# A change to a kernel

A Trainium2 kernel in raw Bass. Each change is traced through the code before it is run; then its result is given, and at the end why.

## The inputs

From the reference program:

~~~python
D_MODEL = 1024
BATCH = 1
SEQ = 256
DEPTH = 1
HG_HEADS = 4
HG_DK = 128
HG_DV = 128
HG_KEY_WIDTH = HG_HEADS * HG_DK
HG_WIDTH = HG_HEADS * HG_DV
HG_CHUNK = 64
MB_HEADS = 8
MB_DH = 64
MB_WIDTH = MB_HEADS * MB_DH
MB_BLOCK = 256
MB_TOPK = 3
MB_QCHUNK = 16
REL_BUCKETS = 32
REL_MAX_DIST = 128
N_GROUPS = 4
EXPERTS_PER_GROUP = 8
N_EXPERTS = N_GROUPS * EXPERTS_PER_GROUP
TOP_K = 2
EXPERT_HIDDEN = 512
MOE_BLOCK = 128
DN_ALPHA = (2.0 * DEPTH) ** 0.25
DN_BETA = (8.0 * DEPTH) ** -0.25
NORM_EPS = 1e-5
IN_SIZES = (HG_KEY_WIDTH, HG_KEY_WIDTH, HG_WIDTH, HG_WIDTH, MB_WIDTH, MB_WIDTH, MB_WIDTH, D_MODEL, D_MODEL)
IN_COLS = sum(IN_SIZES)
DEPTH_2 = 2
FOX_HEADS = 8
FOX_HEAD_DIM = 64
DIFF_HEADS = 4
DIFF_HEAD_DIM = 64
DIFF_V_DIM = 2 * DIFF_HEAD_DIM
FOX_WIDTH = FOX_HEADS * FOX_HEAD_DIM
DIFF_WIDTH = DIFF_HEADS * DIFF_V_DIM
MIX_WIDTH = FOX_WIDTH + DIFF_WIDTH
D_FF = 2816
Q_BLOCK = 128
ROPE_THETA = 10000.0
FFN_RES_WEIGHT = 0.5
IN_COLS_2 = int(sum(IN_SPLITS))
def setup_inputs(seed=0):
    out = dict(first_inputs(seed))
    for name, value in second_inputs(seed + 1).items():
        if name != "x":
            out[name + "_2"] = value
    return out
def setup_inputs(seed=0):
    import zlib
    import numpy as np
    out = dict(_drawn_inputs(seed))
    spreads = {}
    factors = {'lb_logits': 3.875,
     'hg_norm_g': 2.798,
     'rel_bias': 3.114,
     'b_group': 4.058,
     'b_expert': 4.35,
     'ffn1_norm_2': 4.287,
     'lambda_q1_2': 4.528,
     'diff_subln_2': 17.005,
     'ffn2_norm_2': 5.815,
     'final_norm_2': 7.493,
     'mix_norm_2': 2.973,
     'lambda_q2_2': 3.714,
     'lambda_k2_2': 3.305}
    for name, (base, spread) in spreads.items():
        noise = np.random.default_rng([zlib.crc32(name.encode()), seed]).standard_normal(out[name].shape)
        drawn = base * np.exp(spread * noise) if base else spread * noise
        out[name] = __import__('jax').numpy.asarray(drawn.astype(out[name].dtype))
    for name, factor in factors.items():
        out[name] = (out[name] * factor).astype(out[name].dtype)
    return out
~~~

## The kernel

This version passes the check below. Parts that the changes do not touch are left out, as marked.

~~~python
import math
from contextlib import ExitStack
import numpy as np
import concourse.bass as bass
from concourse import mybir
F32 = mybir.dt.float32
F32R = mybir.dt.float32r
I32 = mybir.dt.int32
ALU = mybir.AluOpType
ACT = mybir.ActivationFunctionType
AX = mybir.AxisListType
P = 128
T = 256
TT = T // P
D = 1024
KB = D // P
# ... lines 17 to 28 left out
LAYERS = 2
D_FF = 2816
# ... lines 31 to 56 left out
CONSTS = {"ident": P, "ones": P, "tri": P, "tri_strict": P, "rot": P, "band": SUB * SUB,
          "blk": P // SUB, "rev_group": GROUPS, "rev_expert": EXPERTS, "bucket": T,
          "lam_init": 2 * LAYERS}
LATE = {"cos": T, "sin": T, "causal": TT * T, "forget": LAYERS * KB * 8}
PARAMS = {"b_in": T_BLOCKS, "lb": 8, "hg_g": 4, "ln1_g": 8, "ln1_b": 8, "ln2_g": 8, "ln2_b": 8,
          "rel": 8, "final": 8, "layers": LAYERS * 29}
LAYER_PARAMS = {"ffn1": 8, "mix": 8, "ffn2": 8, "subln": 1, "lam": 4}
ROWS = {"b_router": ROUTED, "forget": LAYERS * 8}
# ... lines 65 to 76 left out
PAIRS = KB // 2
# ... lines 78 to 97 left out
def program(nc, x_in, first_w, moe_w, layer_w, consts_in, late_in, iota_in, params_in, rows_in, b_v_in, out):
    ctx = ExitStack()
    with ctx:
        def sb(name, shape, dt=F32):
            return ctx.enter_context(nc.sbuf_tensor(name, shape, dt))
        def overlaid(name, shape, before, parts, after):
# ... lines 104 to 107 left out
            if after:
                sb(f"{name}_after", [P, after])
            return first, *later
        sems = {}
        def S(name):
            if name not in sems:
                sems[name] = ctx.enter_context(nc.semaphore(name))
            return sems[name]
# ... lines 116 to 126 left out
        x_t = sb("x_t", [P, KB, T])
        h_t = sb("h_t", [P, KB, T])
        sq = sb("sq", [P, KB, T])
        stat = sb("stat", [P, 4, T])
# ... lines 131 to 143 left out
        area, h_hi, h_lo, hid_hi, hid_lo = overlaid(
            "area", [P, AREA], AREA - SPLIT,
            {"h_hi": (KB, T), "h_lo": (KB, T), "hid_hi": (2, T), "hid_lo": (2, T)}, 0)
# ... lines 147 to 164 left out
        kdec = sq[:, :, :].rearrange("p (r h) t -> p r h t", r=2)
# ... lines 166 to 168 left out
        two = carve({"xs": (KB, ASSIGNED + WIN), "ys": (KB, ASSIGNED + WIN), "mixw_t": (ASSIGNED // P, T),
                     "sg": (4 * WIN,), "hid": (4, WIN)})
        xs, ys, mixw_t = two["xs"], two["ys"], two["mixw_t"]
        before_ys = ys.rearrange("p k n -> p (k n)")
        pick, mixw, mixw_2 = (before_ys[:, TT * ASSIGNED * i:TT * ASSIGNED * (i + 1)]
                              .rearrange("p (j n) -> p j n", j=TT) for i in range(3))
        iota = before_ys[:, 3 * TT * ASSIGNED:3 * TT * ASSIGNED + ASSIGNED]
        ys_tok = area[:, 0:ASSIGNED // P * D].rearrange("p (i n) -> p i n", i=ASSIGNED // P)
        routing = probs[:, 0:2, :, :].rearrange("p r a t -> p (r a t)")
# ... lines 178 to 183 stand in the diff
        ps = [ctx.enter_context(nc.psum_tensor(f"bank{i}", [P, 512], F32)) for i in range(8)]
        ring_full = [S(f"ring_full{i}") for i in range(RING)]
        def const(name, parts=P):
            at, n = c_at[name]
            return consts[0:parts, at:at + n]
        def late(name):
            at, n = late_at[name]
            return three["late"][:, at:at + n]
# ... lines 192 to 197 left out
        def gain(name, b):
            at = l_at[name][0] + b
            return cur[:, at:at + 1]
        def halves(bank):
            return ps[bank][:, :].rearrange("p (a t) -> p a t", a=2)
        def settled(eng):
            eng.sem_inc(S("waits_passed"), 1)
# ... lines 205 to 208 left out
        def _(sp):
            def fill(n, src):
                sp.dma_start(ring[:, n % RING, :], src).then_inc(ring_full[n % RING], 16)
            def slot_of(w, at):
                return w[bass.ds(at, 1)].rearrange("a p n -> (a p) n")
            sp.dma_start(x_t[:], x_in).then_inc(S("x_loaded"), 16)
            for n in range(FIRST_SLOTS + 2 * EXPERT_SLOTS):
                if n == 1:
                    sp.dma_start(params[:], params_in).then_inc(S("params_loaded"), 16)
                    sp.dma_start(rows[:], rows_in).then_inc(S("rows_loaded"), 16)
                    sp.dma_start(b_v, b_v_in).then_inc(S("b_v_loaded"), 16)
                    sp.dma_start(consts[:], consts_in).then_inc(S("consts_loaded"), 16)
                if n >= RING and n < FIRST_SLOTS + RING - LAG:
                    sp.wait_ge(S("slot_used"), n - RING + LAG + 1)
                elif n >= RING:
                    sp.wait_ge(S("logits_done"), 1)
                fill(n, first_w[n] if n < FIRST_SLOTS else moe_w[n - FIRST_SLOTS])
            sp.wait_ge(S("meta_ready"), 1)
            with sp.Fori(0, EXPERTS // 2 - 1) as pair:
                for half in range(2):
                    before = sp.value_load(meta[0:1, bass.ds(2 * EXPERTS + 2 * pair + half + 1, 1)],
                                           min_val=1, max_val=EXPERTS + ASSIGNED // WIN)
                    for i in range(EXPERT_SLOTS):
                        if i == 0:
                            sp.wait_ge(S("down_done"), before)
                        fill(FIRST_SLOTS + EXPERT_SLOTS * half + i,
                             slot_of(moe_w, 2 * EXPERT_SLOTS * (pair + 1) + EXPERT_SLOTS * half + i))
            before = sp.value_load(meta[0:1, 3 * EXPERTS - 1:3 * EXPERTS], min_val=1,
                                   max_val=EXPERTS + ASSIGNED // WIN)
            sp.wait_ge(S("down_done"), before)
            settled(sp)
            for i, place in enumerate(RAW):
                sp.dma_start(ring[:, place, :], layer_w[i]).then_inc(layer_full[i], 16)
            with sp.Fori(0, LAYERS * LAYER_SLOTS // len(RAW) - 1) as g:
                for i, place in enumerate(RAW):
# ... lines 244 to 250 stand in the diff
        def _(pool):
            own = Chain(pool, S("pool_own"))
            pool.memset(probs[:], 0.0).then_inc(S("band_p_zero"), 1)
            pool.memset(sq[:], 0.0).then_inc(S("kdec_zero"), 1)
            own(pool.memset(bias_row[:, T:2 * T], NEG))
            pool.wait_ge(S("bias_row_ready"), 1)
            pool.dma_start(scratch, bias_row).then_inc(S("bias_stored"), 16)
            pool.wait_ge(S("bias_stored"), 16)
# ... lines 259 to 264 left out
            def attention(kind, s0, o0):
                scores, outs = attention_units(kind)
                ends = [last for last, _ in outs]
                for s, (what, c) in enumerate(scores):
                    pool.wait_ge(S("recip_ready"), s0 + s + 1)
                    settled(pool)
# ... lines 271 to 282 left out
            pool.wait_ge(S("router_in"), PAIRS)
            pool.dma_start(iota, iota_in).then_inc(S("iota_loaded"), 16)
            pool.memset(xs[:, :, ASSIGNED:], 0.0).then_inc(S("xs_zero"), 1)
            pool.wait_ge(S("x_updates"), 2 * PAIRS)
            pool.dma_start(three["late"], late_in).then_inc(S("late_loaded"), 16)
            own.restart()
            with pool.Fori(0, LAYERS) as layer:
                def norm_lo(norm):
                    for b in range(KB):
                        pool.wait_ge(S("h_hi_ready"), 3 * KB * layer + KB * (norm - 1) + b + 1)
                        settled(pool)
                        pool.tensor_tensor(h_lo[:, b, :], h_t[:, b, :], h_hi[:, b, :].bitcast(F32), ALU.subtract)\
                            .then_inc(S("h_ready"), 1)
                pool.wait_ge(S("hi_ready"), 2 * LAYER_SLOTS * layer + 1)
                settled(pool)
# ... lines 298 to 307 stand in the diff
            def arrived(n, more=0):
                pe.wait_ge(ring_full[n % RING], 16 * (n // RING + 1) + 16 * more)
                return n % RING
            def sub_product(out_ap, n0, i, moving, **flags):
                n = n0 + i // PER_SLOT
                if i % PER_SLOT == 0:
                    arrived(n)
                at = i % PER_SLOT * P
# ... lines 316 to 319 left out
            def half(bank, i, parts=P):
                return ps[bank][0:parts, i * T:(i + 1) * T]
            def column_sums(bank, src, told, n):
                for b in range(KB):
                    if b % 2 == 0:
                        pe.wait_ge(S(told), PAIRS * (n - 1) + b // 2 + 1)
                        settled(pe)
                    last = pe.matmul(half(bank, 0), ones, src[:, b, :], start=b == 0, stop=b == KB - 1)
                last.then_inc(S("sum_ready"), 1)
# ... lines 329 to 407 left out
            for u, (what, b) in enumerate(projection_units()):
# ... lines 409 to 415 left out
                if what == "t":
                    for side in range(2):
                        first = (b + side) * KB + (V_SLOTS * PER_SLOT if b >= 12 else 0)
                        for k in range(KB):
                            last = sub_product(half(u % 4, side), 0, first + k, x_t[:, k, :],
                                               start=k == 0, stop=k == KB - 1)
                else:
                    slot = arrived(4 + b)
                    for j in range(TT):
                        for k in range(KB):
                            m = pe.matmul(half(u % 4, j), x_t[:, k, j * P:(j + 1) * P],
# ... lines 427 to 444 left out
            def hg_sums():
                pe.wait_ge(S("hg_sq_ready"), 1)
                for h in range(HG_HEADS):
                    last = pe.matmul(half(6 + h // 2, h % 2), ones, sq[:, h, :], start=True, stop=True)
# ... lines 449 to 461 left out
            out_product(16, KB * KB, sq)
            column_sums(0, x_t, "x_updates", 1)
            column_sums(1, sq, "sq_ready", 1)
            for j in range(TT):
                out_ap = ps[2][:, j * ROUTED:(j + 1) * ROUTED]
                for k in range(KB):
# ... lines 468 to 470 left out
                    pe.matmul(out_ap, x_t[:, k, j * P:(j + 1) * P], ring[:, (FIRST_SLOTS - 1) % RING, at:at + ROUTED],
# ... lines 472 to 474 left out
            for j in range(TT):
                for k in range(KB):
                    last = pe.transpose(ps[4 + 2 * j + k // 4][:, k % 4 * P:(k % 4 + 1) * P],
                                        x_t[:, k, j * P:(j + 1) * P], ident)
# ... lines 479 to 513 left out
            with pe.Fori(0, EXPERTS // 2) as pair:
                for odd in range(2):
                    packed = pe.value_load(meta[0:1, bass.ds(3 * EXPERTS + 2 * pair + odd, 1)], min_val=1,
# ... lines 517 to 520 left out
                    def weight(i):
                        at = i % PER_SLOT * P
                        if i % PER_SLOT == 0:
                            arrived(n0 + i // PER_SLOT, pair)
                            settled(pe)
                        return ring[:, (n0 + i // PER_SLOT) % RING, at:at + P]
                    with pe.Fori(0, passes) as w:
# ... lines 528 to 535 left out
                        for side in range(2):
                            pe.wait_ge(S("hid_ready"), 2 * before + 2 * w + side + 1)
                            settled(pe)
                            for j in range(KB):
                                for k in range(2):
                                    last = pe.matmul(ps[2 + j // 4][:, j % 4 * WIN:(j % 4 + 1) * WIN],
                                                     weight(64 + side * 16 + j * 2 + k), two["hid"][:, 2 * side + k, :],
# ... lines 543 to 551 left out
                    last = pe.transpose(ps[b][:, k % 4 * P:(k % 4 + 1) * P], ys[:, k, i * P:(i + 1) * P], ident)
                    if k % 4 == 3:
                        last.then_inc(S("ys_tok_done"), 1)
            pe.wait_ge(S("ys_tok_copied"), 2 * (ASSIGNED // P))
            for k in range(KB):
                for i in range(ASSIGNED // P):
                    last = pe.matmul(half(4 + k // 2, k % 2), ys_tok[:, i, k * P:(k + 1) * P], mixw_t[:, i, :],
                                     start=i == 0, stop=i == ASSIGNED // P - 1)
                if k % 2:
# ... lines 561 to 568 stand in the diff
                return first, pe.matmul(out_ap, a_lo, b_hi, start=False, stop=stop, **flags)
            def weight_product(out_ap, q, at, b_hi, b_lo, start, stop, **flags):
                return product(out_ap, w_hi[:, q % 2, at:at + P], w_lo[:, q % 2, at:at + P], b_hi, b_lo,
                               start, stop, **flags)
            with pe.Fori(0, LAYERS) as layer:
                def part_ready(q, part, g=0):
                    pe.wait_ge(S("lo_ready"), 2 * LAYER_SLOTS * layer + 2 * q + (1 if part == "A" else 2) + 16 * g)
                def streamed(out_ap, q0, i, k, last):
                    q = q0 + i // PER_SLOT
                    if i % PER_SLOT in (0, PART_A):
                        part_ready(q, "A" if i % PER_SLOT == 0 else "B")
                    m0, m = weight_product(out_ap, q, i % PER_SLOT * P, h_hi[:, k, :], h_lo[:, k, :],
# ... lines 581 to 585 left out
                def swiglu(at, f, norm):
                    def gate_up(c, g=0):
                        part_ready(at + c, "A", g)
                        pe.wait_ge(S("hid_made"), 2 * CHUNKS * layer + f * CHUNKS + c + 1 + 8 * g)
                        order = [(side, k) for side in range(2) for k in range(KB)]
                        for side, k in sorted(order, key=lambda n: n[1]) if c == 0 else order:
                            if c == 0 and side == 0:
                                norm_block(norm, k)
                            m0, m = weight_product(half(c % 4, side), at + c, (side * KB + k) * P, h_hi[:, k, :],
                                                   h_lo[:, k, :], start=side == k == 0, stop=k == KB - 1,
                                                   skip_group_check=True)
                            if side == 0 and k == 0:
                                m0.then_inc(S("a_begun"), 1)
                        m.then_inc(S("gate_up_done"), 1)
                    def down(c, g=0, first=False, last=False):
                        part_ready(at + c, "B", g)
                        pe.wait_ge(S("hid_made"), 2 * CHUNKS * layer + f * CHUNKS + c + 5 + 8 * g)
                        for j in range(KB):
                            _, m = weight_product(half(4 + j // 2, j % 2), at + c, (2 * KB + j) * P,
                                                  hid_hi[:, c % 2, :], hid_lo[:, c % 2, :],
                                                  start=first and j % 2 == 0, stop=last, skip_group_check=True)
# ... lines 607 to 612 stand in the diff
                        for i in range(RING):
                            gate_up(2 + i, g)
                            down(1 + i, g)
                    for c in range(18, CHUNKS):
                        gate_up(c)
                        down(c - 1)
# ... lines 619 to 625 stand in the diff
                    if u >= 4:
                        pe.wait_ge(S("proj_read"), FIRST_UNITS + LAYER_UNITS * layer + u - 3)
                    if u < V_SLOTS:
                        part_ready(MIX_AT + u, "A")
                        side = (MIX_AT + u) % 2
                        for j in range(TT):
                            tokens = slice(j * P, (j + 1) * P)
                            for k in range(KB):
                                if u == 0 and j == 0:
                                    norm_block(2, k)
                                cols = slice(k * VCOLS, (k + 1) * VCOLS)
                                m0, m = product(half(u % 4, j), h_hi[:, k, tokens], h_lo[:, k, tokens],
# ... lines 638 to 641 left out
                        if u == 0:
                            for j in range(TT):
                                for k in range(KB):
                                    at = late_at["forget"][0] + k * 8
                                    pe.matmul(ps[4][:, j * 8:j * 8 + 8], h_t[:, k, j * P:(j + 1) * P],
                                              three["late"][:, bass.ds(at + KB * 8 * layer, 8)], start=k == 0, stop=False)
# ... lines 648 to 677 left out
                pe.wait_ge(S("ncum_ready"), layer + 1)
                def diff_sums(i):
                    pe.wait_ge(S("od_sq_ready"), 2 * layer + i + 1)
                    for h in (2 * i, 2 * i + 1):
                        m = pe.matmul(half(6 + i, h % 2), ones, sq[:, h, :], start=True, stop=True)
                    m.then_inc(S("od_sum_ready"), 1)
                attention("layer", 8 + 16 * layer, 8 + 12 * layer, {10: lambda: diff_sums(0), 14: lambda: diff_sums(1)})
                pe.wait_ge(S("mix_in_ready"), 4 * layer + 4)
                for j in range(KB):
# ... lines 687 to 693 stand in the diff
        for s in range(1, 6):
            MIX_STEPS.setdefault(V_SLOTS + s * PER_SLOT // 16 - 1, []).append(MIX_AT + V_SLOTS + s)
        def over_chunks(eng, body):
            body(0, 0)
            body(1, 0)
            with eng.Fori(0, 2) as g:
                for i in range(RING):
                    body(2 + i, RING * g)
# ... lines 702 to 704 left out
        def _(act):
            own = Chain(act, S("act_own"))
            def root(name, value, out_ap, in_ap, told):
                act.wait_ge(S(name), value)
                act.activation(out_ap, in_ap, ACT.Sqrt).then_inc(S(told), 1)
            def squares(waited, value):
                for p in range(PAIRS):
                    act.wait_ge(S(waited), PAIRS * (value - 1) + p + 1)
                    settled(act)
                    pair = slice(2 * p, 2 * p + 2)
                    act.activation(sq[:, pair, :], x_t[:, pair, :], ACT.Square).then_inc(S("sq_ready"), 1)
            def layer_norm(n, b, told):
                squares("centred", n)
                root("var_ready", n, stat[:, 2, :], stat[:, 1, :], "std_ready")
                for k in range(KB):
                    act.wait_ge(S("scaled"), KB * (n - 1) + k + 1)
                    m = act.activation(x_t[:, k, :], x_t[:, k, :], ACT.Identity, bias=param(b, k))
# ... lines 722 to 745 left out
            for u, (what, b0) in enumerate(projection_units()):
# ... lines 747 to 749 left out
                for side in range(2 if what == "t" else 0):
                    b = b0 + side
                    src, by = ps[u % 4][:, side * T:(side + 1) * T], param("b_in", b)
                    if b < 4:
                        m = act.activation(q_hg[:, b, :], src, ACT.Silu, bias=by)
                    elif b < 8:
                        act.activation(f_hg[:, b - 4, :], src, ACT.Sigmoid, bias=by)
                        m = act.activation(k_hg[:, b - 4, :], src, ACT.Sigmoid, bias=negb[:, b - 4:b - 3], scale=-1.0)
                    elif b < 12:
                        m = act.activation(g_hg[:, b - 8, :], src, ACT.Silu, bias=by)
# ... lines 760 to 762 left out
                    elif b < 20:
                        m = act.activation(mk[:, b - 16, :], src, ACT.Identity, bias=by)
                    else:
                        m = act.activation(gates[:, b - 20, :], src, ACT.Sigmoid, bias=by)
                m.then_inc(S("proj_read"), 1)
            act.wait_ge(S("hg_o_ready"), 1)
            for i in range(2):
                act.activation(sq[:, 2 * i:2 * i + 2, :], halves(6 + i), ACT.Square)
                m = act.copy(grow[:, 2 * i:2 * i + 2, :], halves(6 + i))
            m.then_inc(S("hg_sq_ready"), 1)
            attention("moba", 0, 0,
                      {3: lambda: root("hg_var_ready", 1, sq[:, 4:8, :], sq[:, 4:8, :], "hg_std_ready")})
# ... lines 775 to 790 left out
            with act.Fori(0, EXPERTS) as e:
# ... lines 792 to 794 left out
                with act.Fori(0, passes) as w:
                    for side in range(2):
                        act.wait_ge(S("up_done"), 2 * before + 2 * w + side + 1)
                        act.activation(two["sg"][:, side * T:(side + 1) * T], ps[side][:, 0:T], ACT.Silu)\
                            .then_inc(S("moe_silu"), 1)
            for n in range(2 * (ASSIGNED // P)):
                act.wait_ge(S("ys_tok_done"), n + 1)
                i, k = n // 2, n % 2
# ... lines 803 to 817 stand in the diff
                    act.wait_ge(layer_full[q % 4], 16 * (LAYER_SLOTS // 4) * layer + 16 * (q // 4 + 1) + 4 * more)
                settled(act)
                act.copy(w_hi[:, q % 2, lo:hi], ring[:, RAW[q % 4], lo:hi]).then_inc(S("hi_ready"), counts)
            def split_step(layer, q, more=0):
                act.wait_ge(S("a_begun"), LAYER_SLOTS * layer + q + 1 + more)
                token_major = MIX_AT <= q < MIX_AT + V_SLOTS
                if not token_major:
                    hi_part(layer, q, "B", more)
                if q < LAYER_SLOTS - 1:
                    hi_part(layer, q + 1, "A", more, 2 if token_major else 1)
            def swiglu(layer, f):
# ... lines 829 to 846 stand in the diff
                    if u < V_SLOTS:
                        m = act.copy(vtok[:, :, u * VCOLS:(u + 1) * VCOLS], halves(u % 4))
                    else:
                        b = 2 * (u - V_SLOTS)
                        m = act.activation(qk[:, b:b + 2, :], halves(u % 4), ACT.Copy,
                                           scale=DH ** -0.5 if b % 8 < 4 else 1.0)
                    m.then_inc(S("proj_read"), 1)
                    if u == 1:
# ... lines 855 to 862 left out
                def diff_squares(i):
                    act.wait_ge(S("o_copied"), 8 + 12 * layer + 2 * i + 2)
                    act.activation(sq[:, 2 * i:2 * i + 2, :], od[:, 2 * i:2 * i + 2, :], ACT.Square)\
                        .then_inc(S("od_sq_ready"), 1)
                def diff_root(i):
                    v = sq[:, 4 + 2 * i:6 + 2 * i, :]
                    root("od_var_ready", 2 * layer + i + 1, v, v, "od_std_ready")
                def mixed_hi(waited, value, lo, hi):
                    act.wait_ge(S(waited), value)
                    settled(act)
                    act.copy(h_hi[:, lo:hi, :], h_t[:, lo:hi, :]).then_inc(S("mix_hi_ready"), 1)
                attention("layer", 8 + 16 * layer, 8 + 12 * layer,
                          {9: lambda: diff_squares(0), 11: lambda: diff_root(0),
                           13: lambda: diff_squares(1), 15: lambda: diff_root(1),
                           17: lambda: mixed_hi("o_copied", 8 + 12 * layer + 8, 0, 2),
                           18: lambda: mixed_hi("diff_made", layer + 1, 4, 8)})
                mixed_hi("o_copied", 8 + 12 * layer + 10, 2, 3)
# ... lines 880 to 889 stand in the diff
            tt, ts, stt = dve.tensor_tensor, dve.tensor_scalar, dve.scalar_tensor_tensor
            def over(a, n, where=1):
                v = a.unsqueeze(where)
                return v.to_broadcast([*v.shape[:where], n, *v.shape[where + 1:]])
            def attention(kind, s0, o0, extra=None):
                scores, outs = attention_units(kind)
                def scores_in(s):
                    what, h = scores[s]
# ... lines 898 to 901 left out
                    settled(dve)
# ... lines 903 to 921 left out
                def output(o):
                    what, h = outs[o][1]
                    dve.wait_ge(S("o_ready"), o0 + o + 1)
                    if what == "d":
                        dst, po, w = od[:, h, :], 0, P
# ... lines 927 to 929 left out
                    dve.tensor_copy(dst, ps[4 + o % 2][po:po + w, 0:T]).then_inc(S("o_copied"), 1)
                for s in range(len(scores) + OUTPUT):
                    if s < len(scores):
                        scores_in(s)
                    if 1 <= s <= len(scores):
                        reciprocals(s - 1)
                    for o, (end, _) in enumerate(outs):
                        if end == s - OUTPUT:
                            output(o)
                    if extra and s in extra:
                        extra[s]()
            def residual(value, x_by, by):
                for b in range(PAIRS):
                    dve.wait_ge(S("wide_done"), PAIRS * (value - 1) + b + 1)
                    settled(dve)
                    xb, pb = x_t[:, 2 * b:2 * b + 2, :], halves(4 + b)
                    if by == 1.0:
                        m = stt(xb, xb, x_by, pb, ALU.mult, ALU.add)
# ... lines 948 to 953 stand in the diff
                dve.wait_ge(S("std_ready"), 2 + value)
                own(dve.reciprocal(stat[:, 3, :], stat[:, 2, :]))
            def norm(value, gain_of):
                rms_stat(value)
                for b in range(KB):
                    stt(h_t[:, b, :], x_t[:, b, :], gain_of(b), stat[:, 3, :], ALU.mult, ALU.mult)\
                        .then_inc(S("h_made"), 1)
            def lo_part(layer, q, part, more=0, counts=1):
                lo, hi = (0, PART_A * P) if part == "A" else (PART_A * P, SLOT)
                dve.wait_ge(S("hi_ready"), 2 * LAYER_SLOTS * layer + 2 * q + (1 if part == "A" else 2) + 2 * more)
                settled(dve)
                tt(w_lo[:, q % 2, lo:hi], ring[:, RAW[q % 4], lo:hi], w_hi[:, q % 2, lo:hi].bitcast(F32),
                   ALU.subtract).then_inc(S("lo_ready"), counts)
            def split_step(layer, q, more=0):
# ... lines 968 to 970 left out
                if q < LAYER_SLOTS - 1:
                    lo_part(layer, q + 1, "A", more, 2 if token_major else 1)
            def layer_norm(n, g):
                dve.wait_ge(S("x_updates"), PAIRS * n)
                dve.wait_ge(S("sum_ready"), 2 * n - 1)
                own(ts(stat[:, 0, :], ps[0][:, 0:T], 1.0 / D, None, ALU.mult))
                for p in range(PAIRS):
                    pair = x_t[:, 2 * p:2 * p + 2, :]
                    tt(pair, pair, over(stat[:, 0, :], 2), ALU.subtract).then_inc(S("centred"), 1)
                dve.wait_ge(S("sum_ready"), 2 * n)
                ts(stat[:, 1, :], ps[1][:, 0:T], 1.0 / D, EPS, ALU.mult, ALU.add).then_inc(S("var_ready"), 1)
                dve.wait_ge(S("std_ready"), n)
                own(dve.reciprocal(stat[:, 3, :], stat[:, 2, :]))
                for k in range(KB):
                    stt(x_t[:, k, :], x_t[:, k, :], param(g, k), stat[:, 3, :], ALU.mult, ALU.mult)\
# ... lines 986 to 989 left out
            tt(lbs[:, 4:8], l0, lbs[:, 0:4], ALU.subtract)
            tt(lbs[:, 8:12], l1, lbs[:, 0:4], ALU.subtract).then_inc(S("lb_shifted"), 1)
# ... lines 992 to 1035 left out
            for i in range(1, NSUB):
# ... lines 1037 to 1045 left out
                if i == 1:
# ... lines 1047 to 1050 left out
                    intra = stat[:, :, :].rearrange("p a (b t) -> p (a b t)", t=SUB)\
# ... lines 1052 to 1059 left out
            flat = stat[:, :, :].rearrange("p a t -> p (a t)").rearrange("p (h j t) -> p h j t", h=4, j=TT)
# ... lines 1061 to 1064 left out
            def hg_variance():
                dve.wait_ge(S("hg_sum_ready"), 1)
                for i in range(2):
                    m = ts(sq[:, 4 + 2 * i:6 + 2 * i, :], halves(6 + i), 1.0 / P, EPS, ALU.mult, ALU.add)
                m.then_inc(S("hg_var_ready"), 1)
            def hg_norm(h):
                if h == 0:
                    dve.wait_ge(S("hg_std_ready"), 1)
                own(dve.reciprocal(sq[:, 4 + h, :], sq[:, 4 + h, :]))
                own(tt(grow[:, h, :], grow[:, h, :], sq[:, 4 + h, :], ALU.mult))
                own.mark(stt(h_t[:, h, :], grow[:, h, :], param("hg_g", h), g_hg[:, h, :], ALU.mult, ALU.mult))
# ... lines 1076 to 1079 left out
            for j in range(KB):
                dve.wait_ge(S("ab_done"), j + 1)
                own(tt(sq[:, j, :], ps[j % 4][:, 0:T], gates[:, j, :], ALU.mult))
                own(tt(stat[:, j % 2, :], ps[j % 4][:, T:2 * T], gates[:, KB + j, :], ALU.mult))
                tt(sq[:, j, :], sq[:, j, :], stat[:, j % 2, :], ALU.add).then_inc(S("mixed_ready"), 1)
            residual(1, ALPHA, 1.0)
# ... lines 1086 to 1105 left out
            tt(shifted, lg, over(gmax, GROUPS, 2), ALU.subtract).then_inc(S("group_shifted"), 1)
# ... lines 1107 to 1114 left out
            own(stt(masked, e1, 3.0 * NEG, masked, ALU.mult, ALU.add))
            own(dve.tensor_reduce(top2, masked, AX.X, ALU.max))
            tt(second, top2, top1, ALU.subtract).then_inc(S("second_shifted"), 1)
# ... lines 1118 to 1136 left out
            own(stt(packed, starts_f, 64.0, before_f, ALU.mult, ALU.add))
            own(stt(packed, packed, 4.0, passes_f, ALU.mult, ALU.add))
# ... lines 1139 to 1146 left out
            for j in range(TT):
                p1, p2 = pos1[:, j:j + 1], pos2[:, j:j + 1]
                own(ts(pick[:, j, :], iota, p1, None, ALU.is_equal))
                m = stt(pick[:, j, :], iota, p2, pick[:, j, :], ALU.is_equal, ALU.add)
# ... lines 1151 to 1162 left out
            with dve.Fori(0, EXPERTS) as e:
# ... lines 1164 to 1167 left out
                with dve.Fori(0, passes_r) as w:
                    at = nc.s_assert_within(start + WIN * w, 0, ASSIGNED,
                                            skip_runtime_bounds_check_because="it begins at an assigned token")
                    for side in range(2):
                        dve.wait_ge(S("moe_silu"), 2 * before + 2 * w + side + 1)
                        tt(two["hid"][:, 2 * side:2 * side + 2, :],
                           two["sg"][:, side * T:(side + 1) * T].rearrange("p (k n) -> p k n", k=2),
# ... lines 1175 to 1179 left out
                                            ps[2 + half][:, :].rearrange("p (k n) -> p k n", k=4))
                    m.then_inc(S("ys_written"), 1)
            dve.memset(lams[:, 7:8], 0.0).then_inc(S("moe_done"), 1)
            residual(2, ALPHA, 1.0)
            layer_norm(2, "ln2_g")
            dve.sem_inc(S("hid_made"), 4)
            dve.wait_ge(S("late_loaded"), 16)
            def swiglu(layer, f):
                at = FFN2_AT * f
# ... lines 1189 to 1198 stand in the diff
                    dve.wait_ge(S("hid_hi_made"), n + 1)
                    settled(dve)
                    tt(hid_lo[:, c % 2, :], hid, hid_hi[:, c % 2, :].bitcast(F32), ALU.subtract)\
                        .then_inc(S("hid_made"), 1)
# ... lines 1203 to 1219 stand in the diff
                split_step(layer, MIX_AT)
                dve.wait_ge(S("forget_done"), layer + 1)
                z = ffs[:, 0, :, :]
                own(dve.tensor_copy(z, ps[4][:, 0:TT * 8].rearrange("p (j n) -> p j n", j=TT)))
                stt(ffs[:, 1, :, :], z, -1.0, z, ALU.mult, ALU.min).then_inc(S("forget_shifted"), 1)
                split_step(layer, MIX_AT + 1)
                dve.wait_ge(S("forget_log"), layer + 1)
                stt(ffs[:, 5, :, :], z, 0.0, ffs[:, 4, :, :], ALU.min, ALU.subtract).then_inc(S("log_f_ready"), 1)
                def rope(r):
                    dve.wait_ge(S("rotated"), 4 * layer + r + 1)
                    pair = qk[:, 2 * r:2 * r + 2, :]
                    turned = rotated[:, r % 2, :, :]
                    own.mark(tt(turned, halves(6 + r % 2), over(late("sin"), 2), ALU.mult))
                    own(tt(pair, pair, over(late("cos"), 2), ALU.mult))
                    tt(pair, pair, turned, ALU.add).then_inc(S("rope_done"), 1)
# ... lines 1235 to 1242 left out
                own(stt(lams[:, 4:5], lams[:, 3:4], cur[:, l_n:l_n + 1], lams[:, 2:3], ALU.subtract, ALU.subtract))
                def diff_variance(i):
                    dve.wait_ge(S("od_sum_ready"), 2 * layer + i + 1)
                    ts(sq[:, 4 + 2 * i:6 + 2 * i, :], halves(6 + i), 1.0 / P, EPS, ALU.mult, ALU.add)\
                        .then_inc(S("od_var_ready"), 1)
                def diff_norm(h):
                    if h % 2 == 0:
                        dve.wait_ge(S("od_std_ready"), 2 * layer + h // 2 + 1)
                        settled(dve)
                    own(dve.reciprocal(sq[:, 4 + h, :], sq[:, 4 + h, :]))
                    own(tt(od[:, h, :], od[:, h, :], sq[:, 4 + h, :], ALU.mult))
                    m = ts(h_t[:, 4 + h, :], od[:, h, :], gain("subln", 0), cur[:, l_n + 1:l_n + 2], ALU.mult, ALU.mult)
# ... lines 1255 to 1258 left out
                def mixed_lo(n, lo, hi):
                    dve.wait_ge(S("mix_hi_ready"), 4 * layer + n)
                    settled(dve)
                    tt(h_lo[:, lo:hi, :], h_t[:, lo:hi, :], h_hi[:, lo:hi, :].bitcast(F32), ALU.subtract)\
                        .then_inc(S("mix_in_ready"), 1)
                attention("layer", 8 + 16 * layer, 8 + 12 * layer,
                          {10: lambda: diff_variance(0), 11: lambda: diff_norm(0), 12: lambda: diff_norm(1),
                           14: lambda: diff_variance(1), 16: lambda: diff_norm(2), 17: lambda: diff_norm(3),
                           18: lambda: mixed_lo(1, 0, 2), 19: lambda: mixed_lo(2, 4, 8)})
                own.wait()
                mixed_lo(3, 2, 3)
                mixed_lo(4, 3, 4)
# ... lines 1271 to 1277 stand in the diff
            norm(3 * LAYERS + 1, lambda b: param("final", b))
def constant_tables():
    idx = np.arange(P)
    t = np.arange(T)
    bucket = np.arange(T, dtype=np.int64)
    half = BUCKETS // 2
    d = np.maximum(bucket, 1).astype(np.float32)
    log_part = half + (np.log(d / np.float32(half)) / np.float32(math.log(MAX_DIST / half))
# ... lines 1286 to 1295 left out
    init = [0.8 - 0.6 * math.exp(-0.3 * n) for n in range(LAYERS)]
# ... lines 1297 to 1331 left out
def layouts(i):
# ... lines 1333 to 1348 left out
    for e in range(EXPERTS):
        up, down = sub_blocks(i["w_gate_up"][0, e]), sub_blocks(i["w_down"][0, e])
        moe_w[4 * e:4 * e + 4] = slots(flat(up[:, 0:2], up[:, 4:6], up[:, 2:4], up[:, 6:8],
                                            down[:, :, 0:2], down[:, :, 2:4]), 4)
    layer_w = np.empty((LAYERS * LAYER_SLOTS, P, SLOT), np.float32)
    for n in range(LAYERS):
        at_n = n * LAYER_SLOTS
        for first, name in ((0, "ffn1"), (FFN2_AT, "ffn2")):
            gu, down = i[f"{name}_w_gate_up_2"][n], i[f"{name}_w_down_2"][n]
            gate, up = sub_blocks(gu[:, :D_FF]), sub_blocks(gu[:, D_FF:])
            for c in range(CHUNKS):
                layer_w[at_n + first + c] = flat(gate[:, c], up[:, c], down[c * P:(c + 1) * P])
        w2 = i["w_in_2"][n]
        fq, fk, fv, _, dq, dk, dv = np.split(w2, np.cumsum([512, 512, 512, 8, 512, 512]), axis=1)
# ... lines 1363 to 1370 left out
    for n in range(LAYERS):
# ... lines 1372 to 1384 left out
    late = np.concatenate([late] + [i["w_in_2"][n][:, FORGET].reshape(KB, P, 8).transpose(1, 0, 2).reshape(P, -1)
                                    for n in range(LAYERS)], axis=1)
# ... lines 1387 to 1400 left out
~~~

## The check

Each version is built for the chip and then run in the instruction-level simulator with its race detector on. The run must end, and the outputs must be finite and agree with the reference within bounds. A version can fail by a data race, a semaphore race, a deadlock, NaN or inf, wrong values, a read of memory that it has not written, or a refusal by the build. The simulator fills memory that was never written with NaN and refuses most reads of bytes that still belong to an earlier tile.

## Change 1, to the kernel above

~~~diff
--- before.py
+++ after.py
@@ -178,6 +178,7 @@
         counts_t = probs[0:EXPERTS, 2, :, :].rearrange("p a t -> p (a t)")
         three = carve({"qk": (16, T), "rot": (2, 2, T), "od": (4, T), "ncum": (T,), "sg": (2, T),
                        "hid": (2, T), "late": (late_n,)}, AREA - SPLIT)
+        three["gate"], three["up"] = three["od"][:, 0:2, :], three["od"][:, 2:4, :]
         qk, od, ncum, rotated = three["qk"], three["od"], three["ncum"], three["rot"]
         scratch = nc.dram_tensor("bias_rows_dram", [8, 2 * T], F32, kind="Internal").ap()
         copies = nc.dram_tensor("bias_copies_dram", [P, MB_HEADS * 2 * T], F32, kind="Internal").ap()
@@ -244,7 +245,7 @@
                     sp.wait_ge(S("lo_ready"), 2 * len(RAW) * g + 2 * i + 2)
                     sp.dma_start(ring[:, place, :], slot_of(layer_w, len(RAW) * (g + 1) + i))\
                         .then_inc(layer_full[i], 16)
-            sp.wait_ge(S("h_made"), KB * (3 * LAYERS + 1))
+            sp.wait_ge(S("h_made"), KB * (LAYERS + 1))
             sp.dma_start(out, h_t[:]).then_inc(S("stored"), 16)
             sp.wait_ge(S("stored"), 16)
         @block.gpsimd
@@ -298,10 +299,8 @@
                 part = slice(0, PART_A * P)
                 pool.tensor_tensor(w_lo[:, 0, part], ring[:, RAW[0], part], w_hi[:, 0, part].bitcast(F32),
                                    ALU.subtract).then_inc(S("lo_ready"), 1)
-                norm_lo(1)
                 norm_lo(2)
                 attention("layer", 8 + 16 * layer, 8 + 12 * layer)
-                norm_lo(3)
                 own.restart()
         @block.tensor
         def _(pe):
@@ -561,8 +560,8 @@
                     last.then_inc(S("wide_done"), 1)
             column_sums(0, x_t, "x_updates", 2)
             column_sums(1, sq, "sq_ready", 2)
-            def norm_sum(value):
-                column_sums(0, sq, "sq_ready", 2 + value)
+            def norm_sum(value, bank=0):
+                column_sums(bank, sq, "sq_ready", 2 + value)
             def product(out_ap, a_hi, a_lo, b_hi, b_lo, start, stop, **flags):
                 first = pe.matmul(out_ap, a_hi, b_hi, start=start, stop=False, **flags)
                 pe.matmul(out_ap, a_hi, b_lo, start=False, stop=False, **flags)
@@ -607,6 +606,7 @@
                             if last and j % 2:
                                 m.then_inc(S("wide_done"), 1)
                     gate_up(0)
+                    norm_sum(3 * layer + norm, 3)
                     gate_up(1)
                     down(0, first=True)
                     with pe.Fori(0, 2) as g:
@@ -619,7 +619,6 @@
                     down(CHUNKS - 1, last=True)
                 def norm_block(norm, k):
                     pe.wait_ge(S("h_ready"), KB * 3 * layer + KB * (norm - 1) + k + 1)
-                norm_sum(3 * layer + 1)
                 swiglu(0, 0, 1)
                 norm_sum(3 * layer + 2)
                 for u in range(LAYER_UNITS):
@@ -687,7 +686,6 @@
                     for k in range(KB):
                         streamed(half(4 + j // 2, j % 2), MIX_AT + V_SLOTS, (16 + j) * KB + k, k,
                                  "wide_done" if j % 2 and k == KB - 1 else None)
-                norm_sum(3 * layer + 3)
                 swiglu(FFN2_AT, 1, 3)
             norm_sum(3 * LAYERS + 1)
         MIX_STEPS = {u: [MIX_AT + u + 1] for u in range(V_SLOTS)}
@@ -803,15 +801,22 @@
                 act.copy(ys_tok[:, i, k * 512:(k + 1) * 512], ps[2 * (i % 2) + k][:, :])\
                     .then_inc(S("ys_tok_copied"), 1)
             layer_norm(2, "ln2_b", "x_updates")
-            def norm(value, split=True, first_slot_of=None):
+            def norm(value, made=None):
                 squares("x_updates", 2 + value)
-                if first_slot_of is not None:
-                    hi_part(first_slot_of, 0, "A")
                 root("var_ready", 2 + value, stat[:, 2, :], stat[:, 1, :], "std_ready")
-                for b in range(KB if split else 0):
-                    act.wait_ge(S("h_made"), KB * (value - 1) + b + 1)
+                for b in range(KB if made is not None else 0):
+                    act.wait_ge(S("h_made"), KB * made + b + 1)
                     settled(act)
                     act.copy(h_hi[:, b, :], h_t[:, b, :]).then_inc(S("h_hi_ready"), 1)
+            def late_norm(value, name, whole):
+                if whole:
+                    act.wait_ge(S("x_updates"), PAIRS * (2 + value))
+                for b in range(KB):
+                    if b % 2 == 0:
+                        act.wait_ge(S("x_updates"), PAIRS * (1 + value) + b // 2 + 1)
+                        settled(act)
+                    act.mul(h_hi[:, b, :], x_t[:, b, :], gain(name, b)).then_inc(S("h_hi_ready"), 1)
+                squares("x_updates", 2 + value)
             def hi_part(layer, q, part, more=0, counts=1):
                 lo, hi = (0, PART_A * P) if part == "A" else (PART_A * P, SLOT)
                 if part == "A":
@@ -829,18 +834,23 @@
                 at = FFN2_AT * f
                 def gate(c, more):
                     n = 2 * CHUNKS * layer + CHUNKS * f + c + more
-                    act.wait_ge(S("gate_up_done"), n + 1)
+                    act.wait_ge(S("gate_scaled"), n + 1)
                     act.wait_ge(S("hid_made"), n + 3)
-                    act.activation(three["sg"][:, c % 2, :], ps[c % 4][:, 0:T], ACT.Silu).then_inc(S("silu_done"), 1)
+                    settled(act)
+                    act.activation(three["sg"][:, c % 2, :], three["gate"][:, c % 2, :], ACT.Silu)\
+                        .then_inc(S("silu_done"), 1)
                     if c < CHUNKS - 1:
                         split_step(layer, at + c + 1, more)
                 split_step(layer, at)
+                root("var_ready", 2 + 3 * layer + 2 * f + 1, stat[:, 2, :], stat[:, 1, :], "std_ready")
                 over_chunks(act, gate)
             own.restart()
             with act.Fori(0, LAYERS) as layer:
-                norm(3 * layer + 1, first_slot_of=layer)
+                hi_part(layer, 0, "A")
+                act.wait_ge(S("gains_ready"), layer + 1)
+                late_norm(3 * layer + 1, "ffn1", False)
                 swiglu(layer, 0)
-                norm(3 * layer + 2)
+                norm(3 * layer + 2, layer)
                 split_step(layer, MIX_AT)
                 for u in range(LAYER_UNITS):
                     act.wait_ge(S("proj_done"), FIRST_UNITS + LAYER_UNITS * layer + u + 1)
@@ -880,10 +890,10 @@
                 mixed_hi("o_copied", 8 + 12 * layer + 12, 3, 4)
                 split_step(layer, MIX_AT + V_SLOTS + 6)
                 split_step(layer, MIX_AT + V_SLOTS + 7)
-                norm(3 * layer + 3)
+                late_norm(3 * layer + 3, "ffn2", True)
                 swiglu(layer, 1)
                 own.restart()
-            norm(3 * LAYERS + 1, split=False)
+            norm(3 * LAYERS + 1)
         @block.vector
         def _(dve):
             own = Chain(dve, S("dve_own"))
@@ -948,6 +958,14 @@
                     else:
                         m = stt(xb, pb, by, xb, ALU.mult, ALU.add)
                     m.then_inc(S("x_updates"), 1)
+            def late_lo(layer, norm, name):
+                def pair(p):
+                    for b in (2 * p, 2 * p + 1):
+                        dve.wait_ge(S("h_hi_ready"), 3 * KB * layer + KB * (norm - 1) + b + 1)
+                        settled(dve)
+                        stt(h_lo[:, b, :], x_t[:, b, :], gain(name, b), h_hi[:, b, :].bitcast(F32),
+                            ALU.mult, ALU.subtract).then_inc(S("h_ready"), 1)
+                return pair
             def rms_stat(value, bank=0):
                 dve.wait_ge(S("sum_ready"), 4 + value)
                 ts(stat[:, 1, :], ps[bank][:, 0:T], 1.0 / D, EPS, ALU.mult, ALU.add).then_inc(S("var_ready"), 1)
@@ -1189,10 +1207,16 @@
                 def hidden(c, more):
                     n = 2 * CHUNKS * layer + CHUNKS * f + c + more
                     hid = three["hid"][:, c % 2, :]
-                    dve.wait_ge(S("silu_done"), n + 1)
+                    gate, up, by = three["gate"][:, c % 2, :], three["up"][:, c % 2, :], stat[:, 3, :]
+                    dve.wait_ge(S("gate_up_done"), n + 1)
                     dve.wait_ge(S("hid_made"), n + 3)
                     settled(dve)
-                    tt(hid, three["sg"][:, c % 2, :], ps[c % 4][:, T:2 * T], ALU.mult).then_inc(S("hid_whole"), 1)
+                    tt(gate, ps[c % 4][:, 0:T], by, ALU.mult).then_inc(S("gate_scaled"), 1)
+                    tt(up, ps[c % 4][:, T:2 * T], by, ALU.mult).then_inc(S("up_scaled"), 1)
+                    dve.wait_ge(S("up_scaled"), n + 1)
+                    dve.wait_ge(S("silu_done"), n + 1)
+                    settled(dve)
+                    tt(hid, three["sg"][:, c % 2, :], up, ALU.mult).then_inc(S("hid_whole"), 1)
                     dve.wait_ge(S("hid_whole"), n + 1)
                     settled(dve)
                     dve.tensor_copy(hid_hi[:, c % 2, :], hid).then_inc(S("hid_hi_made"), 1)
@@ -1203,17 +1227,22 @@
                     if c < CHUNKS - 1:
                         split_step(layer, at + c + 1, more)
                 split_step(layer, at)
+                rms_stat(3 * layer + 2 * f + 1, 3)
                 over_chunks(dve, hidden)
             own.restart()
             with dve.Fori(0, LAYERS) as layer:
                 own.mark(dve.tensor_copy(cur[:, 0:l_n], params[:, bass.ds(p_at["layers"][0] + l_n * layer, l_n)]))
                 own(dve.tensor_copy(cur[:, l_n:l_n + 2], consts[:, bass.ds(c_at["lam_init"][0] + 2 * layer, 2)]))
+                dve.sem_inc(S("gains_ready"), 1)
                 at = l_at["lam"][0]
                 for i in range(2):
                     m = tt(lams[0:DH, i:i + 1], cur[0:DH, at + 2 * i:at + 2 * i + 1],
                            cur[0:DH, at + 2 * i + 1:at + 2 * i + 2], ALU.mult)
                 m.then_inc(S("lam_ready"), 1)
-                norm(3 * layer + 1, lambda b: gain("ffn1", b))
+                first_lo = late_lo(layer, 1, "ffn1")
+                for p in range(PAIRS):
+                    dve.wait_ge(S("x_updates"), PAIRS * (2 + 3 * layer) + p + 1)
+                    first_lo(p)
                 swiglu(layer, 0)
                 residual(3 + 3 * layer, 1.0, 0.5)
                 norm(3 * layer + 2, lambda b: gain("mix", b))
@@ -1271,7 +1300,9 @@
                 split_step(layer, MIX_AT + V_SLOTS + 6)
                 split_step(layer, MIX_AT + V_SLOTS + 7)
                 residual(4 + 3 * layer, 1.0, 1.0)
-                norm(3 * layer + 3, lambda b: gain("ffn2", b))
+                second_lo = late_lo(layer, 3, "ffn2")
+                for p in range(PAIRS):
+                    second_lo(p)
                 swiglu(layer, 1)
                 residual(5 + 3 * layer, 1.0, 0.5)
                 own.restart()
~~~

### Trace

1. The hunks, in order.
 - Setup: `three["gate"]` and `three["up"]` alias `od` rows 0:2 and 2:4.
 - SP: the store waits for `h_made` at `KB * (LAYERS + 1)`, which is 24.
 - Pool: `norm_lo(1)` and `norm_lo(3)` go.
 - PE: `norm_sum` takes a bank. The sums for norms 1 and 3 move behind `gate_up(0)`, into bank 3.
 - ACT: `late_norm` writes `h_hi` from `x_t` times gain. `hi_part(layer, 0, "A")` moves to the top of the layer. Silu reads `three["gate"]`, and a `root` enters `swiglu`.
 - DVE: `late_lo` writes `h_lo`. `hidden` scales both halves by `stat[:, 3, :]`. `rms_stat(…, 3)` enters `swiglu`. `gains_ready`, `gate_scaled` and `up_scaled` are new.

2. Arithmetic. The per-token factor 1/rms comes out of the contraction over D. `ones` gives every partition the same sum, so `stat[:, 3, :]` is a [P, T] row of token factors. Both PSUM halves are [hidden, token], so the multiplication after the product equals the old normalisation. `h_lo` is x·g minus the rounded `h_hi`, the same split as before.

3. `x_updates` values. LN1's residual gives 4, the MoE residual 8, and LN2 tells 12. Residuals 3, 4 and 5 give 16, 20 and 24.
 - Norm 1, layer 0: `PAIRS * (1 + value) + b // 2 + 1` is 9 to 12, which are LN2's pairs. DVE's `PAIRS * (2 + 3 * layer) + p + 1` is also 9 to 12.
 - Norm 3, layer 0: the whole wait is 4·5 = 20. Layer 1, norm 1: 21 to 24 on both engines.
 - All match.

4. Other counters. `sum_ready` and `std_ready` still rise once per norm in order 1, 2, 3 per layer: `3*layer + norm` on PE against `3*layer + 2*f + 1` on DVE and ACT gives 1 and 3 in layer 0, 4 and 6 in layer 1. `h_made` rises 8 per layer plus 8 final, total 24. ACT waits `KB * made + b + 1`, 1..8 and 9..16. `h_hi_ready` and `h_ready` still rise 24 per layer. DVE makes the first eight of `h_ready`, Pool the next, DVE the last, each third behind PE's use of the preceding one.

5. Does the start deadlock? ACT does muls and squares, then `split_step(0)` waits `a_begun`. PE's `gate_up(0)` needs `h_ready` (DVE `first_lo`) and Pool's `lo_ready`. Neither needs the statistic. PE then sums `sq`, which ACT has already squared. DVE does `split_step`, then `rms_stat`, and ACT does its `root` after the same `split_step`. `hidden(0)` follows. In a middle trip ACT waits `gate_scaled` n+1, which DVE posts before waiting `silu_done` n+1. `gate_up(c)` needs only part A, prepared one step earlier. No cycle.

6. Is bank 3 overwritten before DVE reads the sum? `hid_made` starts at 4, so `gate_up(3)`'s own wait, `c + 1` = 4, holds nothing back. In PE order, though, `down(0)` comes earlier and waits `c + 5` = 5, posted by `hidden(0)`, which DVE runs after `rms_stat` and its reciprocal. That closes it. Before the sum, bank 3's older readers are the `ys_tok` copies (PE waited `ys_tok_copied`), chunk 19 of the previous FFN (its `down` waited `hid_made`), or mix and attention, whose consumers precede `mix_in_ready`. `start` clears bits only in bank 3; the Trainium skill's PSUM page limits the clear to that bank's written quadrants, so the open sums in banks 4–7 survive.

7. `h_hi` and `h_lo` overwrite. Norm 1 in layer 1 starts after the first pair only. The first `wide_done` comes from the last `down`, after every `gate_up` in PE order, and `down` reads `hid_hi`, not `h_hi`. Norm 3 follows the mix product, whose later j still read every k. `whole` waits for all four pairs there, and DVE writes `h_lo` only after `h_hi_ready`. Safe in both places. In layer 0, LN2 needs all eight `x_updates`, hence every MoE product that read the area.

8. The moved `hi_part`. In layer 1 it no longer follows `x_updates`. With four RAW places, chunk q shares `w_hi` buffer q%2. Buffer 0 part A was last used by the layer's second-last slot. ACT's last `split_step` waited `a_begun` of the final slot, which PE posts after that `gate_up` ended. So neither ACT's `w_hi` nor Pool's `w_lo` write overtakes PE. The `layer_full` wait inside `hi_part` for A remains.

9. Suspicion: Pool's first `lo_ready` of layer 1 could now arrive before DVE's last part B of layer 0, and PE's `part_ready(…, "B")` or SP's wait could be met wrongly. ACT's `gate(21)` waits `gate_scaled` for chunk 21. DVE posts that from `hidden(21)`, issued after `split_step` at the end of `hidden(20)`, which holds that last part B. The skill's PSUM page calls the VectorE queue strict FIFO. The printed kernel also relies on a later same-engine increment covering an earlier instruction: the `hg_var_ready` pair of `ts` carries one increment on the second. ACT's `hi_ready` then releases Pool, so Pool's increment comes after DVE's.

10. `gate` and `up` in `od`. `od` is read by ACT's `diff_squares` and by DVE, all before `mix_in_ready`. DVE writes gate[c%2] at c after waiting `silu_done` for c−2 in `hidden(c-2)`. `up` is read on DVE after the `up_scaled` wait, and `stat[:, 3, :]` after `own`. ACT reads gate after `gate_scaled`. In layer 0 the MoE tenants have left. Every byte has a writer before its read.

11. `hid_hi` overwrite by `hidden(c)`: DVE waits `gate_up_done` c, and PE ran `down(c-2)` before `gate_up(c)`. PSUM release also holds, since `hid_made` follows both scalings.

12. Gains. `own(...)` waits for both `cur` copies, then `sem_inc(S("gains_ready"), 1)`; ACT waits layer+1. DVE rewrites `cur` for layer 1 only after `h_hi_ready` of norm 3, so ACT's reads have ended.

13. Legality. `act.mul` takes a [P, 1] gain; the skill says ACTIVATE's scale may be a per-partition pointer. Whether this helper passes an AP is not printed. `stt` has two SBUF tensors on the same start quadrant plus a pointer scalar; `tt` has one PSUM input. No space is added.

14. `sq` and `x_t`: ACT's squares overwrite `sq` only behind `x_updates` that follow earlier sums. DVE's residual changes `x_t` only after `sum_ready`, so squares have finished reading.

15. Weighing. No fault was met. The riskiest access is Pool's earlier `w_lo`/`lo_ready` in layer 1, closed by `act.wait_ge(S("gate_scaled"), n + 1)`; next is bank 3, closed by `down(0)`. A residual doubt lies in `act.mul` with an AP and in the unprinted lines. The version should build, end and agree.

Verdict before the run: it passes the check (chance of passing: 84 in 100).

### Result

The version passed the check. It also gave the right result on a Trainium2 chip.

## Why change 1 passed

A near version failed with a data race:

~~~text
RaceCondition: Single-core race (core 0)
WRITE(h_hi) without proper synchronization with prior op READ(h_hi) which is PE instruction #6516, but this WRITE is only synchronized with PE instructions through #6466.
Prior Instruction I-4558 :  PE Matmult out=[dt.float32@bank7_set+256:[[512, 128], [1, 256]]] in=[dt.float32r@h_hi_set:[[2048, 128], [1, 256]], dt.float32r@w_lo_set+5120:[[6144, 128], [1, 128]]] start_tensor_calc=False stop_tensor_calc=False tile_size=(128, 128) tile_position=(0, 0) 
[cut]
~~~

From that version to this one (the hunks that bear on the fault; 3 others are left out):

~~~diff
--- before.py
+++ after.py
@@ -809,5 +809,7 @@
                     settled(act)
                     act.copy(h_hi[:, b, :], h_t[:, b, :]).then_inc(S("h_hi_ready"), 1)
-            def late_norm(value, name):
+            def late_norm(value, name, whole):
+                if whole:
+                    act.wait_ge(S("x_updates"), PAIRS * (2 + value))
                 for b in range(KB):
                     if b % 2 == 0:
@@ -847,5 +849,5 @@
                 hi_part(layer, 0, "A")
                 act.wait_ge(S("gains_ready"), layer + 1)
-                late_norm(3 * layer + 1, "ffn1")
+                late_norm(3 * layer + 1, "ffn1", False)
                 swiglu(layer, 0)
                 norm(3 * layer + 2, layer)
@@ -889,5 +891,5 @@
                 split_step(layer, MIX_AT + V_SLOTS + 6)
                 split_step(layer, MIX_AT + V_SLOTS + 7)
-                late_norm(3 * layer + 3, "ffn2")
+                late_norm(3 * layer + 3, "ffn2", True)
                 swiglu(layer, 1)
                 own.restart()
@@ -947,5 +949,5 @@
                     if extra and s in extra:
                         extra[s]()
-            def residual(value, x_by, by, after=None):
+            def residual(value, x_by, by):
                 for b in range(PAIRS):
                     dve.wait_ge(S("wide_done"), PAIRS * (value - 1) + b + 1)
@@ -957,8 +959,4 @@
                         m = stt(xb, pb, by, xb, ALU.mult, ALU.add)
                     m.then_inc(S("x_updates"), 1)
-                    if after and b:
-                        after(b - 1)
-                if after:
-                    after(PAIRS - 1)
             def late_lo(layer, norm, name):
                 def pair(p):
@@ -1302,5 +1300,8 @@
                 split_step(layer, MIX_AT + V_SLOTS + 6)
                 split_step(layer, MIX_AT + V_SLOTS + 7)
-                residual(4 + 3 * layer, 1.0, 1.0, late_lo(layer, 3, "ffn2"))
+                residual(4 + 3 * layer, 1.0, 1.0)
+                second_lo = late_lo(layer, 3, "ffn2")
+                for p in range(PAIRS):
+                    second_lo(p)
                 swiglu(layer, 1)
                 residual(5 + 3 * layer, 1.0, 0.5)
~~~

The riskiest place is `late_norm` before the second FFN, where ACT overwrites `h_hi` while PE may still be multiplying it in the mix product. Every output block j reads all eight k, yet `wide_done` is posted after each odd j, so the first `x_updates` of that residual does not prove j = 6 and 7 done.

The near version had only the per-pair wait, 17 for b = 0. Its message names the read: `bank7_set+256` is j = 7, `h_hi_set` at offset 0 is k = 0, and `w_lo_set+5120` is buffer 1, block 16, matching (16+7)·8 = 184 = 7·24 + 16. The writing instruction is not named; likely it is `act.mul` for b = 0. The gap of 50 between #6516 and #6466 fits ACT's last `split_step` before `late_norm`: it waits `a_begun` of the final mix slot, which begins at j = 5, k = 0, and 2·24 + 2 = 50 matmuls after that slot's first comes the third product of j = 7, k = 0 (the line that posts `a_begun` there is left out).

Here `act.wait_ge(S("x_updates"), PAIRS * (2 + value))` waits for 20: all four residual pairs, hence j = 7, k = 7. MATMULs complete in program order, the Trainium skill's TensorE page says. The `h_lo` writes follow `h_hi_ready`. They also had to leave `residual`: interleaved, DVE would wait for `h_hi_ready` after the second pair while ACT waited for the fourth (not run).

With False, the first FFN of layer 1 is safe: `wide_done` comes from the last `down`, after every `gate_up`.

The trace in hindsight. The forecast was right. Step 7 decided it: "later j still read every k", closed by the whole wait, is the pair the near version's message names. One detail is false: in step 6 no sums are open in banks 4–7 when the norm sum runs, since `down(0, first=True)` comes after `norm_sum(3 * layer + norm, 3)`; its conclusion stands. Step 15 ranked Pool's write and bank 3 as the riskiest places and did not list the overwrite of step 7. Step 3's four LN2 increments and step 12's reading of `own` rest on left-out lines. Step 9 leans on the printed kernel's habit of one increment covering the earlier instruction. The result settles the doubt about `act.mul` with a [P, 1] gain: it builds, and both the simulator and the chip gave right values. It also leaves no fault shown in the unprinted lines for this input.

To carry over. When a change lets a producer overwrite a matmul operand after each output pair, check whether later output blocks still read that operand; if every block reads all of it, only the last block's completion frees it.
